# A change to a kernel

A Trainium2 kernel in Tile. Each change is traced through the code before it is run; then its result is given, and at the end why.

## The inputs

From the reference program:

~~~python
D_MODEL = 1024
BATCH = 1
SEQ = 512
DEPTH = 2
D_BRANCH = 512
M_HEADS = 4
M_HEAD_DIM = D_BRANCH // M_HEADS
M_CHUNK = 64
M_CONV = 4
R_BLOCKS = 8
R_BLOCK_DIM = D_BRANCH // R_BLOCKS
R_CONV = 4
R_C = 8.0
A_HEADS = 8
A_HEAD_DIM = D_BRANCH // A_HEADS
IDX_HEADS = 8
IDX_DIM = 64
TOPK_MAX = 256
Q_BLOCK = 128
ROPE_THETA = 10000.0
D_FF = 3 * D_MODEL
FFN_CONV = 3
EPS = 1e-6
IN_SPLITS = (
    2 * D_BRANCH,
    D_BRANCH,
    D_BRANCH,
    M_HEADS,
    M_HEADS,
    D_BRANCH,
    D_BRANCH,
    D_BRANCH,
    D_BRANCH,
    D_BRANCH,
    IDX_HEADS * IDX_DIM,
    IDX_DIM,
    IDX_HEADS,
    3 * D_MODEL,
)
N_IN = sum(IN_SPLITS)
CHUNK = 64
D_RWKV = D_MODEL // 2
HEAD_SIZE = 64
N_HEADS = D_RWKV // HEAD_SIZE
D_DECAY_LORA = max(32, int(round(1.8 * D_MODEL ** 0.5 / 32)) * 32)
D_AAA_LORA = max(32, int(round(1.8 * D_MODEL ** 0.5 / 32)) * 32)
D_MV_LORA = max(32, int(round(0.7 * D_MODEL ** 0.5 / 32)) * 32)
D_POOL = D_MODEL // 2
N_MOD = 6 * D_MODEL
def setup_inputs(seed=0):
    out = dict(first_inputs(seed))
    for name, value in second_inputs(seed + 1).items():
        if name != "x":
            out[name + "_2"] = value
    return out
def setup_inputs(seed=0):
    import zlib
    import numpy as np
    out = dict(_drawn_inputs(seed))
    spreads = {}
    factors = {'mlstm_conv_b': 5.5,
     'mlstm_i_bias': 64.0,
     'mlstm_norm': 5.305,
     'rglru_b_a': 44.713,
     'rglru_b_x': 23.775,
     'ffn_conv_b': 3.239,
     'norm_final': 2.729,
     'v_down_2': 2.987,
     'mu_v_2': 7.021,
     'w_up_2': 8.0,
     'a0_2': 8.0,
     'v0_2': 64.0,
     'v_up_2': 2.956,
     'k_k_2': 15.22,
     'k_a_2': 4.192,
     'lnx_g_2': 10.987,
     'lnx_b_2': 60.595,
     'pool_scale_2': 9.388,
     'norm_ffn': 4.118,
     'norm2_g_2': 3.491}
    for name, (base, spread) in spreads.items():
        noise = np.random.default_rng([zlib.crc32(name.encode()), seed]).standard_normal(out[name].shape)
        drawn = base * np.exp(spread * noise) if base else spread * noise
        out[name] = __import__('jax').numpy.asarray(drawn.astype(out[name].dtype))
    for name, factor in factors.items():
        out[name] = (out[name] * factor).astype(out[name].dtype)
    return out
~~~

## The kernel

This version passes the check below. Parts that the changes do not touch are left out, as marked.

~~~python
from contextlib import ExitStack, contextmanager
import ml_dtypes
import numpy as np
import concourse.bass as bass
import concourse.tile as tile
from concourse import mybir
from concourse._compat import with_exitstack
F32 = mybir.dt.float32
BF16 = mybir.dt.bfloat16
F32R = mybir.dt.float32r
I32 = mybir.dt.int32
ACTF = mybir.ActivationFunctionType
ALU = mybir.AluOpType
S = 512
DM = 1024
KD = 8
DEPTH = 2
MB = 4
NH_M = 4
DFF1 = 3072
DFF2 = 2816
UNIT = 1024
EPS_N = 1e-6
EPS_GN = 64e-5
NEG = -1e30
TOPK = 128
RWC = 64
PW = (2, 4, 8, 16)
EXP_HALF = 0.6065306597126334
# ... lines 30 to 35 left out
def _fm(key, kt, mts):
    gm = UNIT // (kt * 128)
    return [(key, g, kt, min(gm, mts - g * gm) * 128) for g in range((mts + gm - 1) // gm)]
def weight_units():
    u = []
    for l in range(DEPTH):
# ... lines 42 to 48 left out
        for c in range(6):
            u += _fm(("fg%d" % c, l), 8, 4) + _fm(("fu%d" % c, l), 8, 4) + _fm(("fd%d" % c, l), 4, 8)
    for l in range(DEPTH):
        u += _fm(("2s", l), 8, 3) + _fm(("2k", l), 8, 4) + _fm(("2r", l), 8, 4) + _fm(("2v", l), 8, 4)
# ... lines 53 to 56 left out
        for c in range(6):
            n = 4 if c < 5 else 2
            u += _fm(("2fg%d" % c, l), 8, n) + _fm(("2fu%d" % c, l), 8, n) + _fm(("2fd%d" % c, l), n, 8)
    return u
UNITS = weight_units()
UIDX = {(k, g): i for i, (k, g, _, _) in enumerate(UNITS)}
VEC = {}
def _vec_plan():
    n = 0
    def add(key, w):
        nonlocal n
        VEC[key] = (n, n + w)
        n += w
# ... lines 70 to 80 left out
NVEC = _vec_plan()
SMALL = {}
def _small_plan():
    n = 0
    for l in range(DEPTH):
        for k, w in (("wa", 512), ("wx", 512), ("wa2", 512), ("g0", 512), ("gv", 512), ("pw", 512)):
            SMALL[(k, l)] = (n, n + w)
            n += w
    return n
NSMALL = _small_plan()
CST = {}
def _cst_plan(block, items):
    o = 0
    for n, w in items:
        CST[n] = (block, o, o + w)
        o += w
    return o
# ... lines 98 to 104 left out
    def put(n, a):
        b, lo, hi = CST[n]
        cs[b][:, lo:hi] = a
# ... lines 108 to 138 left out
def pack(inp):
    inp = {k: np.asarray(v) for k, v in inp.items()}
    W = {}
    def fm(key, w):
        k, n = w.shape
        kt = k // 128
        if n % 128:
            w = np.concatenate([w, np.zeros((k, 128 - n % 128), w.dtype)], 1)
            n = w.shape[1]
        gm = UNIT // (kt * 128) * 128
        w = w.reshape(kt, 128, n).transpose(1, 0, 2)
        for g in range((n + gm - 1) // gm):
            W[key, g] = w[:, :, g * gm:(g + 1) * gm].reshape(128, -1)
    vec = np.zeros((128, NVEC), np.float32)
    def pv(key, a):
        lo, hi = VEC[key]
        vec[:, lo:hi] = np.ascontiguousarray(a).reshape(hi - lo, 128).T
    small = np.zeros((128, NSMALL), np.float32)
    def psm(key, a, r0=0):
        lo, hi = SMALL[key]
        small[r0:r0 + a.shape[0], lo:lo + a.shape[1]] = a
    for l in range(DEPTH):
        w = inp["w_in"][l]
        def c1(n):
            return w[:, OFF1[n][0]:OFF1[n][1]]
# ... lines 164 to 178 left out
        for c in range(6):
            s = slice(c * 512, (c + 1) * 512)
            fm(("fg%d" % c, l), inp["ffn_up"][l][:, :DFF1][:, s])
            fm(("fu%d" % c, l), inp["ffn_up"][l][:, DFF1:][:, s])
            fm(("fd%d" % c, l), inp["ffn_down"][l][s])
        pv(("nmix", l), inp["norm_mix"][l])
        pv(("cw", l), inp["mlstm_conv_w"][l])
# ... lines 186 to 224 left out
        for c in range(6):
            s = slice(c * 512, min((c + 1) * 512, DFF2))
            fm(("2fg%d" % c, l), inp["w_gu_2"][l][:, :DFF2][:, s])
            fm(("2fu%d" % c, l), inp["w_gu_2"][l][:, DFF2:][:, s])
            fm(("2fd%d" % c, l), inp["w_down_2"][l][s])
        pv(("adab", l), inp["ada_b_2"][l])
        pv(("n1", l), inp["norm1_g_2"][l])
# ... lines 232 to 252 left out
    pv(("c", 0), inp["c_2"][0])
    wst = np.zeros((len(UNITS), 128, UNIT), np.float32)
    for i, (k, g, kt, n) in enumerate(UNITS):
        wst[i, :, :kt * n] = W[k, g]
    c0, c1, c2 = consts()
    return {
        "xT": np.ascontiguousarray(inp["x"][0].T),
        "pos": np.ascontiguousarray(inp["positions"]),
        "wst": wst,
        "vec": vec,
        "small": small,
        "c0": c0,
        "c1": c1,
        "c2": c2,
        "ada": np.ascontiguousarray(inp["ada_w_2"]).reshape(DEPTH, 8, 128, 6 * DM),
    }
class Stop(Exception):
    pass
@with_exitstack
def kernel_body(ctx: ExitStack, tc: tile.TileContext, aps: dict, out: bass.AP, taps=None, stop=None,
                           start=None):
    nc = tc.nc
    V, A, G, T = nc.vector, nc.scalar, nc.gpsimd, nc.tensor
    taps = taps or {}
    cp = ctx.enter_context(tc.tile_pool(name="cp", bufs=1))
    wp = ctx.enter_context(tc.tile_pool(name="wp", bufs=2))
    sp = ctx.enter_context(tc.tile_pool(name="sp", bufs=4))
    dp = ctx.enter_context(tc.tile_pool(name="dp", bufs=1, space=bass.MemoryType.DRAM))
    cur = {}
    @contextmanager
    def phase(sb, ps):
        with ExitStack() as e:
            new = {k: (e.enter_context(tc.tile_pool(name="u" + k, bufs=n)), "u") for k, n in sb.items()}
            new.update({k: (e.enter_context(tc.tile_pool(name="p" + k, bufs=n, space=bass.MemoryType.PSUM)), "p")
                        for k, n in ps.items()})
            old = dict(cur)
            cur.update(new)
            yield
            cur.clear()
            cur.update(old)
    def first_of(*tags):
        return next(t for t in tags if t in cur)
    def U(name, tag, shape=(128, 512), dt=F32):
        return cur[tag][0].tile(list(shape), dt, name=name, tag="u" + tag)
    def SM(name, n, bufs=4):
        return sp.tile([128, n], F32, name=name, tag=name, bufs=bufs)
    def MX(name, tag="lin"):
        return cur[tag][0].tile([128, 512], F32, name=name, tag="p" + tag)
    def tap(name, tiles):
        if name in taps:
            o = taps[name]
            for i, t in enumerate(tiles):
                nc.scalar.dma_start(o[i], t.bitcast(F32) if t.dtype == F32R else t)
    def endstage(name):
        if stop == name:
            raise Stop()
    cst = {}
    def load_consts(b):
        if b == 0:
            cst[0] = cp.tile([128, NC0], F32, name="cst0")
            A.dma_start(cst[0], aps["c0"])
            return
        t = cp.tile([128, NC2 + NC3 // 2], F32, name=f"cst{b}", tag="cblk")
        n = NC1 if b == 1 else NC2 + NC3 // 2
        A.dma_start(t[:, :n], aps[f"c{b}"])
        cst[b] = t
        if b == 2:
            cst[3] = t[:, NC2:].bitcast(BF16)
    load_consts(0)
    vec = cp.tile([128, NVEC], F32, name="vec")
    A.dma_start(vec, aps["vec"])
    x = [cp.tile([128, S], F32, name=f"x{k}") for k in range(KD)]
    sums = [cp.tile([128, S], F32, name=f"sums{k}") for k in range(2)]
    for sl in (slice(0, S // 2), slice(S // 2, S)):
        for k in range(KD):
            nc.sync.dma_start(x[k][:, sl], aps["xT"][k * 128:(k + 1) * 128, sl])
    def C(n, lo=0, hi=None):
        k, a, b = CST[n]
        return cst[k][:, a + lo:(b if hi is None else a + hi)]
    def VC(k, l=0):
        a, b = VEC[k, l]
        return vec[:, a:b]
    ident = C("ident")
    def split(src, nm, tag, scale=1.0, ltag=None):
        H = U(nm + "H", tag, dt=F32R)
        L = U(nm + "L", ltag or tag, dt=F32R)
        if isinstance(scale, float) and scale == 1.0:
            A.copy(H, src)
            V.tensor_sub(L, src, H.bitcast(F32))
        else:
            A.activation(H, src, ACTF.Copy if isinstance(scale, float) else ACTF.Identity, bias=0.0, scale=scale)
            V.scalar_tensor_tensor(L, src, scale, H.bitcast(F32), op0=ALU.mult, op1=ALU.subtract)
        return H, L
    def wunit(key, g, early=False, sub=None):
        sub = sub or V.tensor_tensor
        i = UIDX[key, g]
        _, _, kt, n = UNITS[i]
        w = kt * n
        raw = wp.tile([128, UNIT], F32, name="raw", tag="raw", bufs=3)
        if early:
            tag = first_of("fm", "H", "e")
            hl = [[U("w" + p, tag, dt=F32R) for _ in range(2)] for p in "hl"]
        else:
            hl = [[wp.tile([128, UNIT], F32R, name="w" + p, tag="w" + p)] for p in "hl"]
        cut = list(zip(*hl))
        q = w // len(cut)
        nc.sync.dma_start(raw[:, :w], aps["wst"][i, :, :w])
        with tc.high_priority(offset=300):
            for j, (h, l) in enumerate(cut):
                sl = slice(j * q, (j + 1) * q)
                A.copy(h[:, :q], raw[:, sl])
                sub(l[:, :q], raw[:, sl], h[:, :q].bitcast(F32), op=ALU.subtract)
        kc = kt // len(cut)
        def part(k, c):
            o = slice(k % kc * n + c.start, k % kc * n + c.stop)
            return [t[:, o] for t in cut[k // kc]]
        return part
    HALVES = (slice(0, S // 2), slice(S // 2, S))
    ALL = slice(0, S)
    later = []
    soon = []
    def run_soon():
        while soon:
            soon.pop(0)()
    def lin_fm(*a, **k):
        for _ in lin_steps(*a, **k):
            pass
    def lin_steps(key, mts, hs, evac, first=0, last=0, tag="lin", fine=0):
        kt = len(hs)
        gm = UNIT // (kt * 128)
        units = {}
        groups = ([list(range(first))] if first else []) + [[m] for m in range(first, mts - last)]
        groups += [list(range(mts - last, mts))] if last else []
        for ms in groups:
            ps = {m: MX("lnt", first_of("at", "ch", "x") if m < first else tag) for m in ms}
            for m in ms:
                if m // gm not in units:
                    units = {g: u for g, u in units.items() if g >= ms[0] // gm}
                    units[m // gm] = wunit(key, m // gm, ms[0] < first, G.tensor_tensor if fine else None)
            def part(m, sl, k):
                wh, wl = units[m // gm](k, slice((m % gm) * 128, (m % gm) * 128 + 128))
                for i, (w_, h_) in enumerate(((wh, hs[k][0]), (wh, hs[k][1]), (wl, hs[k][0]))):
                    T.matmul(ps[m][:, sl], w_, h_[:, sl], start=(k == 0 and i == 0),
                             stop=(k == kt - 1 and i == 2))
            for sl in (ALL,) if len(ms) == 1 else HALVES:
                if ms[0] < first:
                    while sl is HALVES[1] and later:
                        later.pop(0)()
                    for k in range(kt):
                        for m in ms:
                            part(m, sl, k)
                for m in ms:
                    if m >= first:
                        for k in range(kt):
                            part(m, sl, k)
                            if k == 3:
                                run_soon()
# ... lines 410 to 416 left out
    def lin_tm(*a, **k):
        for _ in tm_steps(*a, **k):
            pass
    def tm_steps(key, hs, evac, first=0, fine=0):
        pts = []
        def ev(m, ps):
            t = U("vT", "v")
            A.copy(t, ps)
            pts.append(t)
        yield from lin_steps(key, 4, hs, ev, first=first, fine=fine)
# ... lines 427 to 432 left out
    def rsqrt(v, n, nm):
        y = SM(nm + "y", n)
        t = SM(nm + "t", n)
        V.tensor_scalar(y.bitcast(I32), v.bitcast(I32), -0.5, float(0x5F3759DF), op0=ALU.mult, op1=ALU.add)
        for _ in range(3):
            V.tensor_mul(t, y, y)
            V.scalar_tensor_tensor(t, t, -0.5, v, op0=ALU.mult, op1=ALU.mult)
            V.scalar_tensor_tensor(y, t, 1.5, y, op0=ALU.add, op1=ALU.mult)
        return y
    def square(k, sl=ALL, g=None):
        for acc, sc in ((sums[0], 1.0),) + (((sums[1], g[:, k:k + 1]),) if g is not None else ()):
            if k == 0:
                A.activation(acc[:, sl], x[k][:, sl], ACTF.Square, scale=sc)
                continue
            sq = U("sq", "v")
            A.activation(sq[:, sl], x[k][:, sl], ACTF.Square, scale=sc)
            if k < 4 or sl is HALVES[1]:
                G.tensor_tensor(acc[:, sl], acc[:, sl], sq[:, sl], op=ALU.add)
            else:
                V.tensor_add(acc[:, sl], acc[:, sl], sq[:, sl])
    def bcast(r, dst, sl):
        dg = U("dg", "v", (128, 256))
        for t in range(2):
            V.tensor_scalar(dg[:, t * 128:(t + 1) * 128], ident, r[:, t:t + 1], None, op0=ALU.mult)
        R = MX("R", first_of("pb", "ch", "nm"))
        T.matmul(R[:, sl], C("ones"), dg, start=True, stop=True)
        A.copy(dst[:, sl], R[:, sl])
    def rms_finish(sl, twice=False):
        ms = MX("ms", first_of("pb", "ch", "nm"))
        for t in range(4 if twice else 2):
            o = sl.start + t % 2 * 128
            T.matmul(ms[:, t:t + 1], sums[t // 2][:, o:o + 128], C("ones", 0, 1), start=True, stop=True)
        n = 4 if twice else 2
        v = SM("rmsv", 4, 2)[:, :n]
        V.tensor_scalar(v[:, 0:2], ms[:, 0:2], 1.0 / DM, EPS_N, op0=ALU.mult, op1=ALU.add)
        if twice:
            V.tensor_scalar(v[:, 2:4], v[:, 0:2], EPS_N, None, op0=ALU.mult)
            V.scalar_tensor_tensor(v[:, 2:4], ms[:, 2:4], 1.0 / DM, v[:, 2:4], op0=ALU.mult, op1=ALU.add)
        r = rsqrt(v, n, "rms")
        if twice:
            bcast(r[:, 2:4], sums[0], sl)
            bcast(r[:, 0:2], sums[1], sl)
        else:
            bcast(r, sums[0], sl)
    def normed(g, shift=None):
        hs = [(U("hH", "h", dt=F32R), U("hL", "h", dt=F32R)) for _ in range(KD)]
        def half(sl):
            for k in range(KD):
                h = U("hn", first_of("fm", "f", "v"), (128, 256))
                V.scalar_tensor_tensor(h, x[k][:, sl], g[:, k:k + 1], sums[0][:, sl], op0=ALU.mult, op1=ALU.mult)
                H, L = hs[k][0][:, sl], hs[k][1][:, sl]
                if shift is None:
                    A.copy(H, h)
                    if k in (1, 3, 5):
                        G.tensor_tensor(L, h, H.bitcast(F32), op=ALU.subtract)
                    else:
                        V.tensor_sub(L, h, H.bitcast(F32))
                else:
                    A.activation(H, h, ACTF.Identity, bias=shift[:, k:k + 1], scale=1.0)
                    V.scalar_tensor_tensor(L, h, shift[:, k:k + 1], H.bitcast(F32), op0=ALU.add, op1=ALU.subtract)
        half(HALVES[0])
        later.append(lambda: half(HALVES[1]))
        return hs
    def taps_conv(ps, taps_w, bias, nt, tag="v"):
        y = U("cv", tag)
        A.activation(y, ps, ACTF.Identity, bias=bias, scale=taps_w[nt - 1])
        for d in range(1, nt):
            V.scalar_tensor_tensor(y[:, d:], ps[:, :S - d], taps_w[nt - 1 - d], y[:, d:], op0=ALU.mult, op1=ALU.add)
        return y
    def both(*gens):
        gens = [iter(g_) for g_ in gens]
        while gens:
            for g_ in list(gens):
                if next(g_, gens) is gens:
                    gens.remove(g_)
            yield
    def together(*gens):
        for _ in both(*gens):
            pass
    def lent(gen, n):
        for _ in range(n):
            if next(gen, gen) is gen:
                return
            yield
    def merge(*a):
        for _ in merge_steps(*a):
            pass
    def merge_steps(key_g, key_b, l, hs, ys, merged, tag, ytag, fine=0):
        yhl = [split(y, "y", ytag, sc) for y, sc in ys]
        gt = []
        def evg(m, ps):
            t = U("gt", tag)
            A.activation(t, ps, ACTF.Tanh, scale=0.5)
            gt.append(t)
        def evb(m, ps):
            if merged[m] is None:
                t = U("mg", tag)
                V.scalar_tensor_tensor(t, gt[m], 1.0, ps, op0=ALU.add, op1=ALU.mult)
                merged[m] = t
            else:
                t = U("mt", tag)
                V.scalar_tensor_tensor(t, gt[m], 1.0, ps, op0=ALU.add, op1=ALU.mult)
                G.tensor_tensor(merged[m], merged[m], t, op=ALU.add)
        sg, sb = lin_steps((key_g, l), 8, hs, evg, fine=fine), lin_steps((key_b, l), 8, yhl, evb, fine=fine)
        for _ in range(8):
# ... lines 538 to 541 left out
    CS = {}
    def rope_tables():
        C2, S2 = U("C2", "rope"), U("S2", "rope")
        CS["c"], CS["s"] = C2, S2
        pi32 = U("pi32", "v", dt=I32)
        A.dma_start(pi32, bass.AP(tensor=aps["pos"].tensor, offset=aps["pos"].offset, ap=[[0, 128], [1, S]]))
        ang = U("ang", "v")
        V.tensor_copy(ang, pi32)
# ... lines 550 to 557 left out
        MAGIC = 12582912.0
        for dst, ph in ((S2, 0.0), (C2, 0.25)):
            k = U("kk", "v")
            V.tensor_scalar(k, ang, float(np.float32(1 / two_pi)), ph, op0=ALU.mult, op1=ALU.add)
            V.tensor_scalar(k, k, MAGIC, None, op0=ALU.add)
            V.tensor_scalar(k, k, MAGIC, None, op0=ALU.subtract)
            r = U("rr", "v")
            V.scalar_tensor_tensor(r, k, -parts[0], ang, op0=ALU.mult, op1=ALU.add)
# ... lines 566 to 572 left out
    def rope(q, n, o, ps=None):
        sw = U("sw", "t")
        for i in range(0, n, 32):
            A.dma_start(sw[i:i + 32], q[i ^ 32:(i ^ 32) + 32])
        V.tensor_mul(o[:n], q[:n] if ps is None else ps, CS["c"][:n])
        G.tensor_tensor(sw[:n], sw[:n], CS["s"][:n], op=ALU.mult)
        G.tensor_tensor(o[:n], o[:n], sw[:n], op=ALU.add)
    def rope_ev(lst, nm, tag):
        def ev(m, ps):
            q = U("rq", "t")
            A.copy(q, ps)
            lst.append(U(nm, tag))
            rope(q, 128, lst[m], ps)
        return ev
    def dsa_mask(j, qi, kid, wcol, masks):
        wd = 128 * (j + 1)
        acc = U("sc", "sc")
        for h in range(8):
            e, p = h % 2, h // 2
            ps = MX("is", "pb")
            T.matmul(ps[:, :wd], qi[p][64 * e:64 * e + 64, j * 128:j * 128 + 128], kid[64 * e:64 * e + 64, :wd],
                     start=True, stop=True)
            rl = U("rl", "rl")
            A.activation(rl[:, :wd], ps[:, :wd], ACTF.Relu, scale=64 ** -0.5 * 8 ** -0.5)
            w_ = wcol[:, j, 4 + h:5 + h]
            if h == 0:
                V.tensor_scalar(acc[:, :wd], rl[:, :wd], w_, None, op0=ALU.mult)
            else:
                V.scalar_tensor_tensor(acc[:, :wd], rl[:, :wd], w_, acc[:, :wd], op0=ALU.mult, op1=ALU.add)
            yield
        V.tensor_add(acc[:, wd - 128:wd], acc[:, wd - 128:wd], C("dmask"))
# ... lines 604 to 610 left out
    def dsa_attend(j, q, k, v, mk, yc):
        wd = 128 * (j + 1)
        pv = MX("pv", "pv")
        lgs, pts = {}, {}
        def softmax(h):
            p, r = h // 2, slice(64 * (h % 2), 64 * (h % 2) + 64)
            ps = MX("at", "at")
            T.matmul(ps[:, :wd], q[p][r, j * 128:j * 128 + 128], k[p][r, :wd], start=True, stop=True)
            lg = lgs[h] = U("lg", "t")
# ... lines 620 to 629 left out
        def transposed(h):
            tp = MX("tp", "at")
            for i in range(j + 1):
                T.transpose(tp[:, i * 128:i * 128 + 128], lgs[h][:, i * 128:i * 128 + 128], ident)
            pts[h] = U("pt", "t")
            A.copy(pts[h][:, :wd], tp[:, :wd])
        def values(h):
            p, r = h // 2, slice(64 * (h % 2), 64 * (h % 2) + 64)
            for i in range(j + 1):
                T.matmul(pv[r, p * 128:p * 128 + 128], v[i][:, h * 64:h * 64 + 64], pts[h][:, i * 128:i * 128 + 128],
                         start=(i == 0), stop=(i == j))
# ... lines 641 to 650 left out
        for p in range(4):
            A.copy(yc[p][:, j * 128:j * 128 + 128], pv[:, p * 128:p * 128 + 128])
    def dsa(q, k, v, qi, kid, wcol, yc):
        masks = {0: C("dmask")}
        for j in range(4):
            yield from both(dsa_attend(j, q, k, v, masks[j], yc), dsa_mask(j + 1, qi, kid, wcol, masks) if j < 3 else ())
    def mlstm(smt, l, q, k, v, mo, ya):
        ifb = VC("ifb", l)
        r = slice(64, 68)
        rf = slice(96, 100)
        T1 = U("T1", "t")
        G.memset(T1, 0.0)
        af = U("af", "t")
        A.activation(af[r], smt[rf], ACTF.Abs, bias=ifb[rf], scale=1.0)
        A.activation(af[r], af[r], ACTF.Exp, scale=-1.0)
        A.activation(af[r], af[r], ACTF.Ln, bias=1.0)
# ... lines 667 to 678 left out
        A.activation(T1[rf], m[r], ACTF.Exp, scale=-1.0)
        yield
        tp = MX("tc", "pb")
        for t in range(4):
            T.transpose(tp[:, t * 128:t * 128 + 128], T1[:, t * 128:t * 128 + 128], ident)
        col = SM("mcol", 4 * 36, 1).rearrange("p (t c) -> p t c", t=4)
        A.copy(col, tp.rearrange("p (t c) -> p t c", t=4)[:, :, 64:100])
        for h in range(4):
            gb = MX("gb", "pb")
            T.matmul(gb, ident[r, 64 + h:65 + h].to_broadcast([4, 128]), Gt[r], start=True, stop=True)
            gs = U("gs", "t")
            A.copy(gs, gb)
            md = U("md", "t")
            V.tensor_add(md.rearrange("p (t c) -> p t c", t=4), gs.rearrange("p (t c) -> p t c", t=4),
                         C("cmask").unsqueeze(1).to_broadcast([128, 4, 128]))
            P = []
            for i in range(4):
                D = U("D", "t")
                A.activation(D[:, i * 128:i * 128 + 128], md[:, i * 128:i * 128 + 128], ACTF.Exp, bias=col[:, i, h:h + 1])
                if i < 3:
                    A.activation(D[:, i * 128 + 128:], gs[:, i * 128 + 128:], ACTF.Exp, bias=col[:, i, h:h + 1])
                sp_ = MX("sp", "pb")
                T.matmul(sp_[:, i * 128:], k[h][:, i * 128:i * 128 + 128], q[h][:, i * 128:], start=True, stop=True)
                V.scalar_tensor_tensor(D[:, i * 128:], sp_[:, i * 128:], 0.25 * 128 ** -0.5, D[:, i * 128:],
# ... lines 703 to 708 left out
            for j in range(4):
                o = MX("o", "pb")
                for i in range(j + 1):
                    T.matmul(o[:, :129], P[i][:, j * 128:j * 128 + 128], v[i][:, h, :], start=(i == 0), stop=(i == j))
                A.copy(num[:, j, :], o[:, :129])
                V.bn_stats(st[:, j], num[:, j, :128])
                V.bn_aggr(mv[:, j], st[:, j])
# ... lines 716 to 727 left out
            yield
            yt = MX("yt", "pb")
            for j in range(4):
                V.tensor_scalar(num[:, j, :128], num[:, j, :128], mv[:, j, 0:1], rd[:, j:j + 1], op0=ALU.subtract,
                                op1=ALU.mult)
                T.transpose(yt[:, j * 128:j * 128 + 128], num[:, j, :128], ident)
# ... lines 734 to 736 left out
    def rglru(l, xc, gl):
# ... lines 738 to 743 left out
        A.activation(t0, t0, ACTF.Exp, scale=-1.0)
        A.activation(t0, t0, ACTF.Ln, bias=1.0)
# ... lines 746 to 751 left out
        for nm in ("wa", "wx"):
            wax[nm] = U("sw" + nm, "t")
            lo = SMALL[nm, l][0]
            nc.sync.dma_start(wax[nm], aps["small"][:, lo:lo + 512])
        ns = tmp[:, 16:20]
        V.tensor_scalar(ns, spl, -2.0, None, op0=ALU.mult)
# ... lines 758 to 777 left out
    def ffn(l, hs, chunks, names, glu, upd, g=None):
        gs = [{} for _ in chunks]
        order = sorted(range(len(chunks)), key=lambda c: chunks[c])
        def gates(c):
            def ev(m, ps):
                gs[c][m] = glu(c, m, ps)
            lin_fm((names[0] % c, l), chunks[c], hs, ev, first=2 if c == order[0] else 0)
        gates(order[0])
        for j, c in enumerate(order):
            hid = []
            def ev_u(m, ps):
                h, sc = gs[c][m](ps)
                hid.append(split(h, "f", "c", sc))
            lin_fm((names[1] % c, l), chunks[c], hs, ev_u, tag="x")
            if c != order[-1]:
# ... lines 793 to 800 left out
    def add1(m, ps, sl=ALL):
        V.tensor_add(x[m][:, sl], x[m][:, sl], ps[:, sl])
    def rms_finish_soon(*a):
        with tc.high_priority(offset=200):
            rms_finish(*a)
    def finishing(mts, upd, g=None):
        def f(m, ps, sl=ALL):
            upd(m, ps, sl)
            square(m, sl, g)
            if m == mts - 1:
                if sl is HALVES[0]:
                    rms_finish(sl, g is not None)
                else:
                    later.append(lambda: rms_finish_soon(sl, g is not None))
        return f
    def mix1(l):
# ... lines 817 to 819 left out
        def ev_v(t, ps):
            vt = U("v", "fd")
            A.copy(vt, ps)
            v.append(vt)
        lin_tm(("av", l), hs, ev_v, first=2)
        if l == 0:
            rope_tables()
        smt = U("smt", "fd")
        lin_fm(("sm", l), 1, hs, lambda m, ps: A.copy(smt, ps))
        tp = MX("wt")
        for t in range(4):
            T.transpose(tp[:, t * 128:t * 128 + 128], smt[:, t * 128:t * 128 + 128], ident)
        wcol = SM("wcol", 48, 1).rearrange("p (t c) -> p t c", t=4)
        A.copy(wcol, tp.rearrange("p (t c) -> p t c", t=4)[:, :, 64:76])
        kid = U("kid", "fd")
        rope(smt, 64, kid)
        A.dma_start(kid[64:128], kid[0:64])
        qi, q, k = [], [], []
        lin_fm(("qi", l), 4, hs, rope_ev(qi, "qi", "fd"))
        lin_fm(("aq", l), 4, hs, rope_ev(q, "q", "fd"))
        lin_fm(("ak", l), 4, hs, rope_ev(k, "k", "fd"))
        yc = [U("yc", "fd") for _ in range(4)]
        cw, cb = VC("cw", l), VC("cb", l)
        qk, mv, mo = [], [], []
        def ev_qk(m, ps):
            y = taps_conv(ps, [cw[:, t * 8 + m:t * 8 + m + 1] for t in range(4)], cb[:, m:m + 1], 4)
            s = U("qk", "fm")
            A.activation(s, y, ACTF.Tanh, scale=0.5)
            V.scalar_tensor_tensor(s, s, 1.0, y, op0=ALU.add, op1=ALU.mult)
            qk.append(s)
        def ev_mv(t, ps):
            vt = U("mv", "fm", (128, 4, 129))
            A.copy(vt[:, :, :128], ps.rearrange("p (h d) -> p h d", h=4))
            G.memset(vt[:, :, 128:129], 1.0)
            mv.append(vt)
        def ev_mo(m, ps):
            t = U("mo", "fm")
            A.activation(t, ps, ACTF.Tanh, scale=0.5)
            mo.append(t)
        def beside():
            yield from lin_steps(("qk", l), 8, hs, ev_qk, fine=1)
            yield from tm_steps(("mv", l), hs, ev_mv, fine=1)
            yield from lin_steps(("mo", l), 4, hs, ev_mo, fine=1)
# ... lines 863 to 867 left out
        def ev_rx(m, ps):
            xc.append(taps_conv(ps, [rcw[:, t * 4 + m:t * 4 + m + 1] for t in range(4)], rcb[:, m:m + 1], 4, "fd"))
        def ev_rg(m, ps):
            gl.append(U("rg", "fd"))
            A.copy(gl[m], ps)
        def beside():
            yield from lin_steps(("rx", l), 4, hs, ev_rx, fine=2)
            yield from lin_steps(("rg", l), 4, hs, ev_rg, fine=2)
# ... lines 876 to 879 left out
        mnh = SM("mnh", 4, 1)
        V.tensor_scalar(mnh, VC("mn", l), 0.5, None, op0=ALU.mult)
        together(rglru(l, xc, gl), merge_steps("g2", "br2", l, hs, [(y, 1.0) for y in yc], merged, "fd", "fd", 2))
        tap(f"yb{l}", gl)
        merge("g0", "br0", l, hs, [(y, mnh[:, i:i + 1]) for i, y in enumerate(ya)], merged, "fd", "fd")
        merge("g1", "br1", l, hs, [(y, 1.0) for y in gl], merged, "fd", "fm")
        mhl = [split(t, "m", "fd", 0.5) for t in merged]
# ... lines 887 to 889 left out
    def ffn1(l):
        hs = normed(VC("nffn", l))
        fcw, fcb = VC("fcw", l), VC("fcb", l)
        def glu(c, m, ps):
            j = 4 * c + m
            y = taps_conv(ps, [fcw[:, t * 24 + j:t * 24 + j + 1] for t in range(3)], fcb[:, j:j + 1], 3)
            A.activation(y, y, ACTF.Gelu_apprx_tanh)
            def fin(ps_u):
                V.tensor_mul(y, y, ps_u)
                return y, 1.0
            return fin
        ffn(l, hs, [4] * 6, ("fg%d", "fu%d", "fd%d"), glu, add1, VC("nfin") if l == DEPTH - 1 else None)
        tap(f"xf{l}", x)
        endstage(f"xf{l}")
    def final_norm(g):
        for sl in HALVES:
            if sl is HALVES[1]:
                later.pop(0)()
            for k in range(KD):
                V.scalar_tensor_tensor(x[k][:, sl], x[k][:, sl], g[:, k:k + 1], sums[0][:, sl], op0=ALU.mult,
                                       op1=ALU.mult)
                nc.sync.dma_start(out[k * 128:(k + 1) * 128, sl], x[k][:, sl])
    mods = [cp.tile([128, 48], F32, name=f"mod{l}") for l in range(DEPTH)]
    gains = [cp.tile([128, 16], F32, name=f"gain{l}") for l in range(DEPTH)]
    csilu = cp.tile([128, 8], F32, name="csilu")
# ... lines 915 to 940 left out
    def small(nm, l, tag):
        t = U("sm_" + nm, tag)
        lo = SMALL[nm, l][0]
        nc.sync.dma_start(t, aps["small"][:, lo:lo + 512])
        return t
    vfd = dp.tile([4, 128, 512], F32, name="vfd")
    def upd(md, o):
        def f(m, ps, sl=ALL):
            V.scalar_tensor_tensor(x[m][:, sl], ps[:, sl], md[:, o + m:o + m + 1], x[m][:, sl], op0=ALU.mult, op1=ALU.add)
        return f
    xd = dp.tile([8, 128, 512], F32, name="xd")
    def mix2(l, fused):
# ... lines 953 to 961 left out
        om = SM("om", 15, 1)
        V.tensor_scalar(om, mu, -1.0, 1.0, op0=ALU.mult, op1=ALU.add)
        def shift(y_, ps, c):
            A.activation(y_, ps, ACTF.Identity, bias=0.0, scale=om[:, c:c + 1])
            V.scalar_tensor_tensor(y_[:, 1:], ps[:, :S - 1], mu[:, c:c + 1], y_[:, 1:], op0=ALU.mult, op1=ALU.add)
        def shift_ev(lst, c0, nm, tag):
            def ev(m, ps):
                lst.append(U(nm, tag))
                shift(lst[m], ps, c0 + m)
            return ev
# ... lines 972 to 982 left out
        rows = {"wup": ("wa2", 0, 64), "aup": ("wa2", 64, 128), "gup0": ("g0", 0, 128), "gup1": ("gv", 0, 32),
                "vup": ("gv", 32, 64)}
        def lora(nm, src, i, ps=None, start=True, stop=True, tag="T2"):
            ps = ps or MX("lo", tag)
            n, lo, hi = rows[nm]
            T.matmul(ps, wsm[n][lo:hi, i * 128:i * 128 + 128], src[lo:hi], start=start, stop=stop)
            return ps
        for k in range(KD):
            if fused:
                V.scalar_tensor_tensor(x[k], x[k], VC("nfin")[:, k:k + 1], sums[1], op0=ALU.mult, op1=ALU.mult)
            nc.sync.dma_start(xd[k], x[k])
        rw = Rwkv(l, ss, rr, kf, vf, y, lora, hb)
        def preps(p):
            while len(kf) <= p:
                yield
            yield from rw.prep(p)
            while len(rr) <= p:
                yield
            rw.prep_r(p)
        def kr():
            yield from lin_steps(("2k", l), 4, hs, shift_ev(kf, 4, "kf", "f"), fine=2)
            yield from lin_steps(("2r", l), 4, hs, shift_ev(rr, 0, "rr", "f"), fine=2)
        together(kr(), *[preps(p) for p in range(4)])
        rw.begin()
        def ev_vf(m, ps):
            shift(vf[m], ps, 8 + m)
            rw.bonus(m)
# ... lines 1010 to 1012 left out
        def ev_p(g, ps):
            win = PW[g]
            z = U("z", "v")
            A.copy(z, ps)
            cs = U("cs", "v")
            V.tensor_tensor_scan(cs, C("ones")[:, 0:1].to_broadcast([128, S]), z, 0.0, op0=ALU.mult, op1=ALU.add)
# ... lines 1019 to 1021 left out
            V.tensor_sub(d[:, :win], d[:, :win], z[:, :win])
            V.scalar_tensor_tensor(d[:, win:], d[:, win:], 1.0 / win, z[:, win:], op0=ALU.mult, op1=ALU.subtract)
            def project():
                p2 = MX("p2")
                T.matmul(p2, pwt[:, g * 128:g * 128 + 128], d, start=True, stop=True)
                t = U("yb2", "f")
                A.copy(t, p2)
                yb.append(t)
            soon.append(project)
# ... lines 1031 to 1033 left out
        def ev_g1(m, ps):
            gt1.append(U("gt1", "bk"))
            A.activation(gt1[m], ps, ACTF.Tanh, scale=0.5)
        def ev_b1(m, ps):
            merged[m] = U("mg", "f")
            V.scalar_tensor_tensor(merged[m], gt1[m], 1.0, ps, op0=ALU.add, op1=ALU.mult)
        def beside():
            yield from lin_steps(("2p", l), 4, hs, ev_p, fine=2)
            tap(f"2yb{l}", yb)
            yield from lin_steps(("2g1", l), 8, hs, ev_g1, fine=2)
        NQ = S // (2 * RWC)
# ... lines 1045 to 1047 left out
        for _ in fill:
# ... lines 1049 to 1053 left out
        def ev_g0(m, ps):
            gt0.append(U("gt0", "H"))
            A.activation(gt0[m], ps, ACTF.Tanh, scale=0.5)
# ... lines 1057 to 1061 left out
        tap(f"2ya{l}", y)
        lin_fm(("2g0", l), 8, hs, ev_g0, tag="T2")
        yhl = [split(t, "y", "h") for t in y]
        endstage(f"2mix{l}")
        for k in range(KD):
            nc.sync.dma_start(x[k], xd[k])
        def ev_b0(m, ps):
            t = U("mt", "f")
            V.scalar_tensor_tensor(t, gt0[m], 1.0, ps, op0=ALU.add, op1=ALU.mult)
            G.tensor_tensor(merged[m], merged[m], t, op=ALU.add)
        lin_fm(("2pr0", l), 8, yhl, ev_b0, tag="T2")
        mhl = [split(t, "m", "bk", 0.5, "ar") for t in merged]
        lin_fm(("2out", l), 8, mhl, finishing(8, upd(md, 16)), last=2)
        tap(f"2xm{l}", x)
        endstage(f"2xm{l}")
    def ffn2(l):
        md = mods[l]
        hs = normed(gains[l][:, 8:16], md[:, 24:32])
        def glu(c, m, ps):
            y = U("sg", "v")
            A.activation(y, ps, ACTF.Silu)
            def fin(ps_u):
                V.tensor_mul(y, y, ps_u)
                return y, 1.0
            return fin
        ffn(l, hs, [4] * 5 + [2], ("2fg%d", "2fu%d", "2fd%d"), glu, upd(md, 40))
        tap(f"2xf{l}", x)
    def c4(t):
        return t.rearrange("p (c t) -> p c t", c=4)
    def msk(n, hi=128):
        return C(n)[:hi].unsqueeze(1).to_broadcast([hi, 4, CST[n][2] - CST[n][1]])
    class Rwkv:
        NC = S // RWC
        def __init__(self, l, ss, rr, kf, vf, y, lora, hb):
            self.l, self.ss, self.rr, self.kf, self.vf, self.y, self.lora, self.hb = l, ss, rr, kf, vf, y, lora, hb
            self.AR, self.BK, self.W, self.k2 = [], [], [], []
            self.ka = SM("ka", 8, 2)
            V.tensor_scalar(self.ka[:, 0:4], VC("ka", l), 0.5, None, op0=ALU.mult)
            V.tensor_scalar(self.ka[:, 4:8], VC("ka", l), -0.5, 1.0, op0=ALU.mult, op1=ALU.add)
            self.wc = SM("wc", self.NC * 4, 2).rearrange("p (c q) -> p c q", c=self.NC)
            self.AH, self.BKT, self.TT = {}, {}, {}
            self.st = None
        def prep(self, p):
# ... lines 1105 to 1118 left out
            yield
            n2 = MX("n2", "ch")
            for t in range(4):
                T.matmul(n2[:, 2 * t:2 * t + 2], sq[:, t * 128:t * 128 + 128], C("hsel"), start=True, stop=True)
# ... lines 1123 to 1127 left out
            rb = U("rnb", "f", (128, 8, 64))
            A.copy(rb, rn.unsqueeze(2).to_broadcast([128, 8, 64]))
            yield
            Rn = MX("Rn", "ch")
            for t in range(4):
                T.transpose(Rn[:, t * 128:t * 128 + 128], rb[:, 2 * t:2 * t + 2].rearrange("p h d -> p (h d)"), ident)
# ... lines 1134 to 1139 left out
            W = U("W", "f")
            A.activation(W, Lc, ACTF.Exp)
            Wi = U("Wi", "f")
            A.activation(Wi, Lc, ACTF.Exp, scale=-1.0)
            G.tensor_tensor(Lc, Lc, lw, op=ALU.subtract)
            A.activation(Lc, Lc, ACTF.Exp)
            V.scalar_tensor_tensor(a, a, 1.0, kk, op0=ALU.add, op1=ALU.mult)
            G.tensor_copy(self.wc[:, :, p], W.rearrange("p (c t) -> p c t", c=NC)[:, :, RWC - 1])
            yield
            for q in range(2):
                hs_ = slice(q * 256, q * 256 + 256)
                bk = U("bk", "bk", (128, 4, 2, 64))
                V.scalar_tensor_tensor(bk[:, :, 0], c4(a[:, hs_]), 0.5, c4(Wi[:, hs_]), op0=ALU.mult, op1=ALU.mult)
                V.tensor_mul(bk[:, :, 1], c4(k2[:, hs_]), c4(Wi[:, hs_]))
                ar = U("ar", "ar", (128, 4, 2, 64))
                V.tensor_mul(ar[:, :, 0], c4(Lc[:, hs_]), c4(kk[:, hs_]))
                self.BK.append(bk)
                self.AR.append(ar)
            self.W.append(W)
            self.k2.append(k2)
        def prep_r(self, p):
            rr = self.rr[p]
            for q in range(2):
                hs_ = slice(q * 256, q * 256 + 256)
                V.tensor_mul(self.AR[2 * p + q][:, :, 1], c4(self.W[p][:, hs_]), c4(rr[:, hs_]))
            V.scalar_tensor_tensor(rr, rr, VC("rk", self.l)[:, p:p + 1], self.k2[p], op0=ALU.mult, op1=ALU.mult)
        def bonus(self, p):
            l, vf = self.l, self.vf
            bp = MX("bp", "ch")
            T.matmul(bp, C("bones"), self.rr[p], start=True, stop=True)
            if l:
                ps = self.lora("vup", self.ss[2], p, tag="ch")
                sv = U("sv", "v")
                A.activation(sv, ps, ACTF.Tanh, bias=self.hb[:, 8 + p:9 + p], scale=0.5)
                dv = U("dv", "v")
                nc.sync.dma_start(dv, vfd[p])
                V.tensor_sub(dv, dv, vf[p])
                V.scalar_tensor_tensor(sv, sv, 1.0, dv, op0=ALU.add, op1=ALU.mult)
                V.scalar_tensor_tensor(vf[p], sv, 0.5, vf[p], op0=ALU.mult, op1=ALU.add)
            else:
                nc.sync.dma_start(vfd[p], vf[p])
            V.tensor_mul(self.y[p], vf[p], bp)
            A.activation(self.y[p], self.y[p], ACTF.Identity, bias=VC("lb", l)[:, p:p + 1])
        def begin(self):
            self.sbd = [t.rearrange("p (q h v) -> p q h v", q=4, h=2) for t in sums]
            self.swd = U("swd", "f", (128, 4, 64))
            for t in self.sbd:
                G.memset(t.rearrange("p q h v -> p (q h v)"), 0.0)
        def invert(self, c):
# ... lines 1189 to 1191 left out
            for h in range(2):
                am = c4(MX("am", "T2"))
                r = slice(64 * h, 64 * h + 64)
                for p in range(4):
                    T.matmul(am[:, p], BK[2 * p + c // 4][r, c % 4].rearrange("p s t -> p (s t)"),
# ... lines 1197 to 1199 left out
                for e in range(2):
                    (A.copy if e else V.tensor_copy)(ab[64 * h + 32 * e:64 * h + 32 * e + 32],
                                                     ah[32 * e:32 * e + 32, :, 32 * e:32 * e + 32])
                A.copy(corner[64 * h:64 * h + 32], ah[0:32, :, 32:64])
                for p in range(4):
                    self.AH[p, c, h] = ah[:, p]
                yield
            def spread(t):
                return t.unsqueeze(2).to_broadcast([128, 4, 4, 32])
            def blocks(n):
                return C(n).rearrange("p (g c) -> p g c", g=4).unsqueeze(1).to_broadcast([128, 4, 4, 32])
            def q32(t):
                return t[:, :128].rearrange("p (q c) -> p q c", q=4)
# ... lines 1213 to 1221 left out
            for b in (2, 4, 8, 16):
                px = MX("px", "T2").rearrange("p (q g c) -> p q g c", q=4, g=4)
                for p in range(4):
                    T.matmul(px[:, p], abd[:, p], spread(tn)[:, p], start=True, stop=True)
                X = U("X", "f", (128, 4, 4, 32))
                V.tensor_mul(X, px, blocks("lv%d" % b))
                X = X.rearrange("p q g c -> p q (g c)")
                yield
                p2 = MX("p2", "T2").rearrange("p (q g c) -> p q g c", q=4, g=4)
                for p in range(4):
                    T.matmul(p2[:, p], X[:, p], spread(tt)[:, p], start=True, stop=True)
# ... lines 1233 to 1235 left out
            TT = U("TT", "H", (128, 4, 4, 32))
            G.tensor_tensor(TT, spread(tt), blocks("bd"), op=ALU.mult)
            TT = TT.rearrange("p q g c -> p q (g c)")
            px, X = q32(MX("px", "T2")), U("X", "f", (128, 4, 32))
            up, lo = [slice(64 * h, 64 * h + 32) for h in range(2)], [slice(64 * h + 32, 64 * h + 64) for h in range(2)]
            for h in range(2):
                for p in range(4):
                    T.matmul(px[lo[h], p], corner[up[h], p], tn[up[h], p], start=True, stop=True)
                A.copy(X[lo[h]], px[lo[h]])
            yield
            bt = c4(MX("bt", "T2"))
            b2 = U("b2", "f", (128, 4, 128))
            for p in range(4):
# ... lines 1249 to 1251 left out
            bkt = U("bkt", "H", (128, 4, 128))
            A.copy(bkt, bt)
            yield
            p2 = q32(MX("p2", "T2"))
            for h in range(2):
                for p in range(4):
# ... lines 1258 to 1263 left out
        def chain(self, Q):
            AR, AH, BKT, TT, wc, vf, y = self.AR, self.AH, self.BKT, self.TT, self.wc, self.vf, self.y
            sbd, swd, NC = self.sbd, self.swd, self.NC
            for e in range(2):
# ... lines 1268 to 1270 left out
                if e == 0:
                    vt = MX("vt", "ch")
                    for p in range(4):
                        T.transpose(vt[:, p * 128:p * 128 + 128], vf[p][:, c * 64:c * 64 + 128], ident)
                    vts = U("vts", "f")
                    A.copy(vts, vt)
                    yps = MX("yp", "ch")
                    yield
                uv = U("uv", "f", (128, 4, 2, 64))
                A.copy(uv[64:128], vts[64 * e:64 * e + 64].rearrange("p (q h d) -> p q h d", q=4, h=2))
                R = MX("Rp", "ch")
                for p in range(4):
# ... lines 1283 to 1290 left out
                if st is not None:
                    R = MX("Ra", "ch")
# ... lines 1293 to 1296 left out
                    for h in range(2):
                        r = slice(64 * h, 64 * h + 64)
                        V.tensor_sub(Rs[r], Rs[r], Rv[:, :, h])
                    yield
                up_ = MX("up", "ch")
                for p in range(4):
                    T.matmul(up_[:, p * 64:p * 64 + 64], TT[p, c], Rs[:, p], start=True, stop=True)
                upv = up_[:, :256].rearrange("p (q v) -> p q v", q=4)
                A.copy(uv[0:64, :, 0], upv[0:64])
                V.tensor_copy(uv[0:64, :, 1], upv[64:128])
                yield
                old = st
                if c < NC - 1:
                    sn = MX("sn", "ch")
                    for p in range(4):
                        for h in range(2):
# ... lines 1313 to 1316 left out
                    for h in range(2):
                        r = slice(64 * h, 64 * h + 64)
                        if old is None:
                            V.tensor_copy(new[r, :, h], snv[r])
# ... lines 1321 to 1328 left out
                    for h in range(2):
                        o = yps[64 * e:64 * e + 64, (2 * p + h) * 64:(2 * p + h) * 64 + 64]
                        T.matmul(o, AH[p, c, h][:, 64:128], uv[:, p, h], start=(old is None),
                                 stop=(old is None or h == 1))
                yield
                if c < NC - 2:
                    for h in range(2):
                        r = slice(64 * h, 64 * h + 64)
                        V.tensor_mul(swd[r], st[r, :, h], wc[r, c + 1].unsqueeze(2).to_broadcast([64, 4, 64]))
                if e:
                    yv = yps.rearrange("p (h v) -> p h v", h=8)
                    bs = SM("gst", 48, 2).rearrange("p (h c) -> p h c", h=8)
                    mv = SM("gmv", 16, 2).rearrange("p (h c) -> p h c", h=8)
                    for h in range(8):
                        V.bn_stats(bs[:, h], yv[:, h])
                        V.bn_aggr(mv[:, h], bs[:, h])
                    vv = SM("gvv", 8, 2)
                    V.tensor_scalar(vv, mv[:, :, 1], EPS_GN, None, op0=ALU.add)
                    rs = rsqrt(vv, 8, "gn")
                    yn = U("yn", "f", (128, 8, 64))
                    V.tensor_sub(yn, yv, mv[:, :, 0:1].to_broadcast([128, 8, 64]))
                    V.tensor_mul(yn, yn, rs.unsqueeze(2).to_broadcast([128, 8, 64]))
                    yield
                    yt = MX("ytt", "ch")
                    for p in range(4):
                        T.transpose(yt[:, p * 128:p * 128 + 128], yn[:, 2 * p:2 * p + 2].rearrange("p h v -> p (h v)"),
                                    ident)
                    t0 = (c // 2) * 128
                    for p in range(4):
                        yy = y[p][:, t0:t0 + 128]
                        V.scalar_tensor_tensor(yy, yt[:, p * 128:p * 128 + 128], VC("lg", self.l)[:, p:p + 1], yy,
                                               op0=ALU.mult, op1=ALU.add)
    try:
        ps_f = dict(lin=4, nm=1, x=3)
        if start != "block2":
            load_consts(1)
            with phase(dict(rope=2), {}):
                with phase(dict(v=4), ps_f):
                    for sl in HALVES:
                        for k in range(KD):
                            square(k, sl)
                        if sl is HALVES[0]:
                            rms_finish(sl)
                    later.append(lambda: rms_finish(HALVES[1]))
                for l in range(DEPTH):
                    with phase(dict(v=4, fd=22, sc=3, rl=2, t=8, fm=16, h=16), dict(lin=3, pv=1, pb=2, at=2)):
                        mix1(l)
                    with phase(dict(c=20, ada=4, pad=2, v=12, h=16, e=8), ps_f):
                        ffn1(l)
        else:
            with phase(dict(ada=8, v=4), ps_f):
                while ada_todo:
                    ada_step()
                for sl in HALVES:
                    for k in range(KD):
                        square(k, sl)
                rms_finish(HALVES[0])
                later.append(lambda: rms_finish(HALVES[1]))
        load_consts(2)
        tap("mods", mods)
        for l in range(DEPTH):
            with phase(dict(v=3, bk=8, ar=8, s=3, w=2, f=21, H=12, h=16), dict(lin=2, T2=3, ch=3)):
                mix2(l, l == 0 and start != "block2")
            with phase(dict(c=20, pad=6, v=12, h=16, e=8), ps_f):
                ffn2(l)
        with phase(dict(v=4), ps_f):
            final_norm(VC("fin"))
    except Stop:
        pass
def kernel(**inputs):
    import concourse.bacc as _bacc
    import concourse.tile as _tile
    from concourse.bass_utils import run_bass_kernel_spmd as _run
    nc = _bacc.Bacc("TRN2", target_bir_lowering=False, num_devices=1)
    arrays, aps = {}, {}
    for name, a in pack(inputs).items():
        arrays[f"in_{name}_dram"] = a
        aps[name] = nc.dram_tensor(f"in_{name}_dram", a.shape, mybir.dt.from_np(a.dtype), kind="ExternalInput").ap()
    out = nc.dram_tensor("out_0_dram", (DM, S), F32, kind="ExternalOutput").ap()
    with _tile.TileContext(nc) as tc:
        kernel_body(tc, aps, out)
    r = _run(nc, [arrays], core_ids=[0])
    return np.ascontiguousarray(r.results[0]["out_0_dram"].T)[None]
~~~

## The check

Each version is built for the chip and then run in the instruction-level simulator with its race detector on. The run must end, and the outputs must be finite and agree with the reference within bounds. A version can fail by a data race, a semaphore race, a deadlock, NaN or inf, wrong values, a read of memory that it has not written, or a refusal by the build. The simulator fills memory that was never written with NaN and refuses most reads of bytes that still belong to an earlier tile. Tile gives a tile its slot at its first write; tiles of one tag take their slots in the order in which the code first writes them, while other ready work may be reordered; a deadlock over slots is found when the kernel is built. The race detector takes semaphore waits and drains, with what follows from them, as order. Queue order serves between TensorE's matmuls and transposes, except in the row-tile case below; on another engine it does not order a compute instruction's write after an earlier compute instruction's read, whatever the distance. It also counts as data races, when nothing orders them, two engines on one PSUM bank and 32-partition quadrant, reads included; two matmuls from different row tiles of one tiling mode into one bank and quadrant; and two Pool instructions in which different Q7 cores both read or both write the same 16 partitions, the cores being counted from each operand's start partition. A wait on an engine's compute instruction covers its earlier compute instructions. Most reads of SBUF or PSUM bytes last written under another tensor's name are refused, padding included.

## Change 1, to the kernel above

~~~diff
--- before.py
+++ after.py
@@ -353,7 +353,7 @@
             tag = first_of("fm", "H", "e")
             hl = [[U("w" + p, tag, dt=F32R) for _ in range(2)] for p in "hl"]
         else:
-            hl = [[wp.tile([128, UNIT], F32R, name="w" + p, tag="w" + p)] for p in "hl"]
+            hl = [[wp.tile([128, UNIT // 2], F32R, name="w" + p, tag="w" + p, bufs=5) for _ in range(2)] for p in "hl"]
         cut = list(zip(*hl))
         q = w // len(cut)
         nc.sync.dma_start(raw[:, :w], aps["wst"][i, :, :w])
@@ -1371,7 +1371,7 @@
                             rms_finish(sl)
                     later.append(lambda: rms_finish(HALVES[1]))
                 for l in range(DEPTH):
-                    with phase(dict(v=4, fd=22, sc=3, rl=2, t=8, fm=16, h=16), dict(lin=3, pv=1, pb=2, at=2)):
+                    with phase(dict(v=3, fd=22, sc=3, rl=2, t=7, fm=16, h=16), dict(lin=3, pv=1, pb=2, at=2)):
                         mix1(l)
                     with phase(dict(c=20, ada=4, pad=2, v=12, h=16, e=8), ps_f):
                         ffn1(l)
@@ -1387,7 +1387,7 @@
         load_consts(2)
         tap("mods", mods)
         for l in range(DEPTH):
-            with phase(dict(v=3, bk=8, ar=8, s=3, w=2, f=21, H=12, h=16), dict(lin=2, T2=3, ch=3)):
+            with phase(dict(v=3, bk=8, ar=8, s=3, w=2, f=19, H=12, h=16), dict(lin=2, T2=3, ch=3)):
                 mix2(l, l == 0 and start != "block2")
             with phase(dict(c=20, pad=6, v=12, h=16, e=8), ps_f):
                 ffn2(l)
~~~

### Trace

1. The diff has three hunks.
   - `wunit`, non-early branch: each of `wh` and `wl` becomes two `[128, 512]` F32R tiles with `bufs=5`. It was one `[128, 1024]` tile in a pool with `bufs=2`. This moves `cut`, `q` and `kc`.
   - mix1 phase: tag `uv` goes from 4 to 3 slots and tag `ut` from 8 to 7. PSUM stays `lin=3, pv=1, pb=2, at=2`.
   - mix2 phase: tag `uf` goes from 21 to 19 slots.

2. Space. The old weight tiles took 2 tags × 2 × 4096 = 16384 bytes per partition; the new ones take 2 × 5 × 2048 = 20480, so growth is 4096. mix1 drops two slots of at least 2048 bytes, which is at least 4096, and mix2 drops two `f` slots. The ffn phases are printed as c=20, ada=4, pad=2, v=12, h=16, e=8: 62 slots against 69 in the new mix1. No phase's need exceeds the old peak, provided each tag's largest tile is 2048 bytes, as the printed shapes are. Space closes.

3. Do the half tiles index correctly? For kt=8, n=128: w=1024, q=512, kc=4. At k=0 the columns are 0..127 of cut[0]; at k=3, 384..511; at k=4, `k // kc` = 1 and the columns are 0..127 of cut[1]; at k=7, 384..511 of cut[1]. For kt=4, n=256: q=512, kc=2; k=3, m%2=1 gives 1*256+128..512 of cut[1]. For kt=2, n=512: kc=1; k=1 gives cut[1], columns up to 512. `sl` covers raw 0..511 and 512..1023, both filled by the DMA of `raw[:, :w]`. Every read is inside written bytes.

4. Can five half slots starve the weights? `last=2` with kt=8 puts m=6 and m=7 in one group, which is two units, or 4 tiles of `wh`; 5 slots hold them. The old pool held 2 units, which is 4 halves, so the new one holds no fewer. The copy and subtract remain on ScalarE and on VectorE or GpSimd, all SBUF operands. Nothing fails here.

5. Who uses tag `v` in mix1? `rope_tables` has `ang`, `kk` and `rr` alive together, three on the printed lines; the omitted lines may add more. `taps_conv` puts one `cv` per call there. `tm_steps` has `t = U("vT", "v")`, `A.copy(t, ps)`, `pts.append(t)`, then `yield from lin_steps(key, 4, hs, ev, ...)`.

6. How many `vT` tiles must live at once? `lin_steps` is called with mts=4, so `ev` runs for m=0,1,2,3 and fills `pts` with four tiles, each of 128 features by 512 tokens. Nothing printed reads them inside `ev`; the reading is in the omitted lines after the generator. The consumer fixes its shape: `ev_mv(t, ps)` does `ps.rearrange("p (h d) -> p h d", h=4)` into a 128-token tile, and `ev_v` copies a full 512-wide `ps` which `values` indexes as `v[i][:, h * 64:h * 64 + 64]`. So each token block's evacuation needs all four feature tiles, and every feature tile is needed by all four token blocks.

7. Run the slots with v=3. `lin_tm(("av", l), hs, ev_v, first=2)` gives vT0, vT1 and vT2 slots 0, 1 and 2. vT3's first write needs one released. vT0 is released only after its reads for token blocks 0 to 3.

8. Could reordering let vT0's four transposes run before vT3 is written? Each token block has its own PSUM result, held until its evacuation, and that evacuation needs vT3. Four blocks open together would need four PSUM tiles while m=3's own product still occupies a `lin` tile awaiting its copy into vT3. With `lin=3`, two remain. The omitted lines do not show the tag used; with `lin` the way out is closed, and `pb` or `at` has only two. vT3 waits for vT0's release, and vT0's last reader waits on a bank that only vT3 can free: a cycle.

9. The other cuts. `t` 8 to 7 and `f` 21 to 19 depend on omitted parts of mlstm, rglru, prep and invert, so no count is formed. They come later than the first `lin_tm`.

10. Weighing: the weight split is sound in indices, space and lifetime. The deciding place is four simultaneously needed `vT` tiles in a three-slot tag, met at the first layer's mix1. Slot cycles are found when the kernel is built. The forecast is a deadlock there; the remaining doubt is the unseen transposing lines.

Verdict before the run: it deadlocks (chance of passing: 8 in 100).

### Result

The version deadlocked.

~~~text
DeadlockException: Deadlock detected!
Tile cst2_17737 (needed by I-17738, InstDMACopy from kernel.py::317) is waiting for a slot of tag 'cblk' of pool 'cp' (bufs=1); all of that tag's slots are held by cst1_103.
Tile mnh_12226 (needed by I-12227, InstTensorScalarPtr from kernel.py::881) is waiting for a slot of tag 'mnh' (without tag= or offset=, a tile's tag is its name) of pool 'sp' (bufs=1); all of that tag's slots are held by mnh_3489.
Tile om_24916 (needed by I-24917, InstTensorScalarPtr from kernel.py::963) is waiting for a slot of tag 'om' (without tag= or offset=, a tile's tag is its name) of pool 'sp' (bufs=1); all of that tag's slots are held by om_17822.
Tile h2b_25140 (needed by I-25141, InstTensorScalarPtr from kernel.py::981) is waiting for a slot of tag 'h2b' (without tag= or offset=, a tile's tag is its name) of pool 'sp' (bufs=1); all of that tag's slots are held by h2b_18056.
Tile raw_819 (needed by I-824, InstDMACopy from kernel.py::359) is waiting for a slot of tag 'raw' (without tag= or offset=, a tile's tag is its name) of pool 'wp' (bufs=3); all of that tag's slots are held by raw_681, raw_727, raw_773.
Tile wh_683 (needed by I-689, InstTensorCopy from kernel.py::363) is waiting for a slot of tag 'wh' (without tag= or offset=, a tile's tag is its name) of pool 'wp' (bufs=5); all of that tag's slots are held by wh_585, wh_586, wh_636, wh_637, wh_682.
Tile vT_521 (needed by I-522, InstTensorCopy from kernel.py::424) is waiting for a slot of tag 'uv' of pool 'uv' (bufs=3); all of that tag's slots are held by vT_445, vT_447, vT_484.
Tile vt_537 (needed by I-538, InstMatmult from kernel.py::430) is waiting for a slot of tag 'plin' of pool 'plin' (bufs=3); all of that tag's slots are held by lnt_486, vt_523, vt_530.
If the tiles on a line above must be live at the same time, raise bufs= for their tag or give some of them another tag.
  line 1408, in kernel: with _tile.TileContext(nc) as tc:
~~~

## Trying a fix

Steps 6 to 8 found this: `vT_521` is the fourth tile, and `vT_445`, `vT_447` and `vT_484` hold tag `uv`, `bufs=3`. `vt_537` finds `plin` held by `lnt_486`, `vt_523` and `vt_530`. `v=4` must return; one spare `wl` half slot pays for it.

~~~diff
--- before.py
+++ after.py
@@ -354,5 +354,6 @@
             hl = [[U("w" + p, tag, dt=F32R) for _ in range(2)] for p in "hl"]
         else:
-            hl = [[wp.tile([128, UNIT // 2], F32R, name="w" + p, tag="w" + p, bufs=5) for _ in range(2)] for p in "hl"]
+            hl = [[wp.tile([128, UNIT // 2], F32R, name="w" + p, tag="w" + p, bufs=5 if p == "h" else 4)
+                   for _ in range(2)] for p in "hl"]
         cut = list(zip(*hl))
         q = w // len(cut)
@@ -1372,5 +1373,5 @@
                     later.append(lambda: rms_finish(HALVES[1]))
                 for l in range(DEPTH):
-                    with phase(dict(v=3, fd=22, sc=3, rl=2, t=7, fm=16, h=16), dict(lin=3, pv=1, pb=2, at=2)):
+                    with phase(dict(v=4, fd=22, sc=3, rl=2, t=7, fm=16, h=16), dict(lin=3, pv=1, pb=2, at=2)):
                         mix1(l)
                     with phase(dict(c=20, ada=4, pad=2, v=12, h=16, e=8), ps_f):
~~~

Four `vT` tiles again fit tag `uv`, so `vt` tiles can drain. The weights now take nine half slots, 18432 bytes, 2048 above the original; `t=7` pays at least that in mix1. Four `wl` halves still hold the two units of a `last=2` group. The main doubt is a deadlock that the first one hid: `t=7` in mlstm, rglru or dsa, or `f=19` in mix2, where left-out lines hide some live tiles. Chance of passing: 57 in 100.

The patched version passed the check.

The run confirms that four `uv` slots end the deadlock, and that `t=7`, `f=19` and nine half slots pass together, though not on a chip; no cut was tested alone. The patch cures the fault, giving up the `v` cut and the fifth `wl` slot. "`v=4` must return" is too strong: `vT` needs four slots, and `fm` might lend them, on the printed count. The doubt about mlstm, rglru and dsa guessed at left-out lines.

## Why change 1 failed

The rule, from the message's closing advice and borne out by the run, is that tiles that are written before any of them can be released need that many slots of their tag; fewer serve only where the readers of one can finish, and so release it, before the last is written. Before the change `v=4` covered the four tiles that `tm_steps` collects in `pts`, so the token blocks could start with every feature tile already written. The lines for tags other than `uv` and `plin` were likely work queued behind the cycle.

On a chip. The build stops while the instructions are being ordered, so no program exists and nothing reaches a chip.

The trace in hindsight. Steps 6 to 8 decided it, and they hold.

Step 2 is false where it says that each tag's largest tile is 2048 bytes, "as the printed shapes are": `U("mv", "fm", (128, 4, 129))` is 516 × 4 = 2064 bytes. Step 2 also gives ffn1's tags for both ffn phases: ffn2's line has `pad=6` and no `ada`, though its total is the same 62 slots. Step 5 is false for `ev_rx`, which passes "fd" to `taps_conv`, so those `cv` tiles are not in tag `v`.

Steps 7 and 8 rested on left-out lines for the transposes' tag and for when vT0 is released; the message settles the tag as `plin`. Step 9 formed no count for `t=7` and `f=19`; both stand in the patched version, which passed, so neither cut deadlocks there. Its pass also shows that its own space fits, with one `wl` half slot fewer and one `v` slot more than in the change.

To carry over. When a change lowers `bufs` of a tag, count the tiles of that tag that the code writes before the first of them can be released, a list that a helper fills included, and check whether free slots of the tags that the readers write could let them finish with one tile before the last is written.
